# A change to a kernel

A Trainium2 kernel in raw Bass. Each change is traced through the code before it is run; then its result is given, and at the end why.

## The inputs

From the reference program:

~~~python
D_MODEL = 1024
BATCH = 1
SEQ = 1024
DEPTH = 2
N_HEADS_A = 8
HEAD_DIM_A = 64
ROPE_DIM_A = HEAD_DIM_A // 4
DILATED_BRANCHES = ((128, 1), (512, 4), (2048, 16))
MLA_HEADS = 8
MLA_NOPE = 64
MLA_ROPE = 32
MLA_V = 64
MLA_Q_RANK = 256
MLA_KV_RANK = 128
ROPE_THETA = 500000.0
Q_BLOCK = 128
MIX_A = N_HEADS_A * HEAD_DIM_A
MIX_B = MLA_HEADS * MLA_V
ATTN_IN = 3 * MIX_A + MLA_Q_RANK + MLA_KV_RANK + MLA_ROPE
D_INNER = 2 * D_MODEL
SSD_HEADDIM = 64
SSD_HEADS = D_INNER // SSD_HEADDIM
SSD_GROUPS = 4
D_STATE = 128
D_CONV = 4
CHUNK = 256
XBC_DIM = D_INNER + 2 * SSD_GROUPS * D_STATE
SSD_IN = D_INNER + XBC_DIM + SSD_HEADS
N_GROUPS = 4
EXPERTS_PER_GROUP = 8
N_EXPERTS = N_GROUPS * EXPERTS_PER_GROUP
TOP_K_IN_GROUP = 2
D_EXPERT = 512
MOE_BLOCK = 128
NORM_EPS = 1e-6
kernel_name = 'hybrid_dilated_mla_ssd_hmoe'
~~~

The reference program's inputs, by name, type and shape:

~~~text
x: float32 [1, 1024, 1024]
positions: int32 [1, 1024]
attn_norm: float32 [1, 1024]
w_in_attn: float32 [1, 1024, 1952]
mla_q_norm: float32 [1, 256]
w_uq: float32 [1, 256, 768]
mla_kv_norm: float32 [1, 128]
w_ukv: float32 [1, 128, 1024]
w_out_attn: float32 [1, 1024, 1024]
ssd_norm: float32 [1, 1024]
w_in_ssd: float32 [1, 1024, 5152]
conv_w: float32 [1, 4, 3072]
conv_b: float32 [1, 3072]
dt_bias: float32 [1, 32]
a_log: float32 [1, 32]
d_skip: float32 [1, 32]
gate_norm: float32 [1, 2048]
w_out_ssd: float32 [1, 2048, 1024]
moe_norm: float32 [2, 1024]
w_group: float32 [2, 1024, 4]
b_group: float32 [2, 4]
w_router: float32 [2, 1024, 32]
b_router: float32 [2, 32]
w_gate: float32 [2, 32, 1024, 512]
w_up: float32 [2, 32, 1024, 512]
w_down: float32 [2, 32, 512, 1024]
final_norm: float32 [1024]
~~~

## The kernel

This version passes the check below. Parts that the changes do not touch are left out, as marked.

~~~python
import math
from contextlib import ExitStack
import numpy as np
import concourse.bass as bass
from concourse import mybir
F32 = mybir.dt.float32
I32 = mybir.dt.int32
F32R = mybir.dt.float32r
ALU = mybir.AluOpType
ACT = mybir.ActivationFunctionType
AX = mybir.AxisListType
P = 128
D = 1024
S = 1024
NT = S // P
ND = D // P
# ... lines 17 to 19 left out
HA, DH, ROPE_A = 8, 64, 16
HB, NOPE, ROPE_B, DV = 8, 64, 32, 64
KB = NOPE + ROPE_B
# ... lines 23 to 29 left out
XBC = DI + 2 * G * N
SSD_IN = DI + XBC + HS
CONV = 4
NG, EPG, NE, DE = 4, 8, 32, 512
# ... lines 34 to 39 stand in the diff
BLOCK_OF = (0,) * 4 + (1,) * 4 + (0, 0, 1, 1)
V_ATTN, V_MOE, V_SSD = 0, ND, 3 * ND
V_QN = 4 * ND
# ... lines 43 to 53 left out
C_STRICT = C_UPPER + P
C_ROTA = C_STRICT + P
C_ROTB = C_ROTA + P
# ... lines 57 to 63 stand in the diff
C_BLK = C_GDESC + NG
NC_ = C_BLK + (NBLK - NE)
def constants():
    c = np.zeros((P, NC_), np.float32)
    c[:, C_ID:C_ID + P] = np.eye(P)
    q = np.arange(P)[:, None]
    dist = q + (S - P) - np.arange(S)[None, :]
    many = sum(((dist >= 0) & (dist <= w) & (dist % d == 0)).astype(np.float64) for w, d in BRANCHES)
    c[:, C_MASKA:C_MASKA + S] = np.where(many > 0, np.log(np.maximum(many, 1)), NEG)
    c[:, C_MASKB:C_MASKB + S] = np.where(dist >= 0, 0.0, NEG)
    i = np.arange(P)[None, :]
    c[:, C_UPPER:C_UPPER + P] = q <= i
    c[:, C_STRICT:C_STRICT + P] = q < i
    def rotation(size, starts, half):
        r = np.zeros((size, size), np.float32)
# ... lines 79 to 81 left out
                r[s + n, s + half + n] = 1.0
        return r
    c[:, C_ROTA:C_ROTA + P] = rotation(P, (0, DH), ROPE_A // 2)
# ... lines 85 to 91 stand in the diff
        c[s:s + ROPE_A, C_FA] = np.tile(frequencies(ROPE_A), 2)
    c[:ROPE_B, C_FB] = np.tile(frequencies(ROPE_B), 2)
    c[:, C_DESC:C_DESC + EPG] = EPG - np.arange(EPG)
    c[:, C_GDESC:C_GDESC + NG] = NG - np.arange(NG)
    c[:, C_BLK:C_BLK + NBLK - NE] = np.arange(NBLK - NE)
    return c
PRIMED = 4
class Stage:
# ... lines 100 to 103 left out
    def sb(self, name, shape, dt=F32):
        return self.ctx.enter_context(self.nc.sbuf_tensor(f"{self.name}_{name}", shape, dt))
    def ps(self, name, shape, dt=F32):
        return self.ctx.enter_context(self.nc.psum_tensor(f"{self.name}_{name}", shape, dt))
    def sem(self, name, primed=True):
        s = self.nc.alloc_semaphore(f"{self.name}_{name}")
        self.sems.append(s)
        if primed:
            self.loop_sems.append(s)
        return s
# ... lines 114 to 133 left out
    def __init__(self, eng, sem, base=0):
        self.eng, self.sem, self.base, self.n = eng, sem, base, 0
# ... lines 136 to 139 left out
def load_stage(nc, K, A):
    with Stage(nc, "load") as st:
# ... lines 142 to 144 left out
        block = st.ctx.enter_context(nc.Block())
        @block.sync
        def _(sp):
            sp.dma_start(pos[:, :], A["positions"].partition_broadcast(P)).then_inc(loaded, 16)
            sp.dma_start(K.consts[:, :], A["consts"]).then_inc(loaded, 16)
            sp.dma_start(K.vecs[:, :], A["vecs"]).then_inc(loaded, 16)
            sp.dma_start(K.X[:, :, :], A["x"].rearrange("(t p) d -> p t d", p=P)).then_inc(loaded, 16)
# ... lines 152 to 174 left out
        def _(act):
            for n, (size, c, s) in enumerate(((P, K.cosA, K.sinA), (KB, K.cosB, K.sinB))):
                act.wait_ge(angle, n + 1)
                nc.scalar.activation(s[0:size, :], r[2 * n][0:size, :], ACT.Sin)
                nc.scalar.activation(c[0:size, :], r[2 * n + 1][0:size, :], ACT.Sin).then_inc(sine, 1)
def norm_stage(nc, K, gain, name, hn_dram=None, final=None, prefetch=None, split=False):
    with Stage(nc, name) as st:
        loaded, squares, mean, root, rstd_ok = (st.sem(n) for n in ("loaded", "squares", "mean", "root", "rstd_ok"))
        rows, turned, kept, lowered = (st.sem(n) for n in ("rows", "turned", "kept", "lowered"))
        squares_act, high_ok = st.sem("squares_act"), st.sem("high_ready")
        stored = [st.sem(f"stored{a}") for a in range(2)]
# ... lines 186 to 191 left out
        block = st.ctx.enter_context(nc.Block())
        @block.vector
        def _(dve):
# ... lines 195 to 205 left out
            nc.vector.tensor_scalar(ss[:, :], ss[:, :], 1.0 / D, EPS, ALU.mult, ALU.add).then_inc(mean, 1)
# ... lines 207 to 210 left out
            for t in range(NT):
                if final is not None:
                    dve.wait_ge(rows, t + 1)
# ... lines 214 to 228 left out
        def _(act):
# ... lines 230 to 232 left out
            for t in range(NT // 2, NT):
                if t >= NT // 2 + 2:
                    act.wait_ge(squares_act, t - NT // 2 - 1)
                nc.scalar.activation(junk_act[:, t % 2, :], K.X[:, t, :], ACT.Square, accum_out=ss[:, t:t + 1]).then_inc(squares_act, 1)
# ... lines 237 to 239 left out
            for t in range(NT):
                if t >= 2:
                    if final is None:
                        act.wait_ge(turned, t - 1)
                    if final is not None or hn_dram is not None:
                        act.wait_ge(stored[t % 2], 16 * (t // 2))
                nc.scalar.activation(hn[t % 2][:, :], K.X[:, t, :], ACT.Copy, scale=rstd[:, t:t + 1]).then_inc(rows, 1)
# ... lines 247 to 252 left out
        def _(pe):
            if final is not None:
                return
            for t in range(NT):
                pe.wait_ge(rows, t + 1)
                if t >= 2:
                    pe.wait_ge(kept, t - 1)
                for j in range(ND):
                    last = nc.tensor.transpose(tp[t % 2][:, j, :], hn[t % 2][:, j * P:(j + 1) * P], K.ident)
                last.then_inc(turned, 1)
        @block.sync
        def _(sp):
            if final is not None:
                sp.dma_start(gf[:, :], final.partition_broadcast(P)).then_inc(loaded, 16)
            dram = K.out if final is not None else hn_dram
            if dram is None:
                return
            for t in range(NT):
                sp.wait_ge(kept if final is not None else rows, t + 1)
                sp.dma_start(dram[t * P:(t + 1) * P, :], hn[t % 2][:, :]).then_inc(stored[t % 2], 16)
            if prefetch is not None:
                prefetch(sp)
            for a in range(2):
                sp.wait_ge(stored[a], 16 * (NT // 2))
            sp.nop()
def qk_stage(nc, K, A):
    with Stage(nc, "qk") as st:
        SETS = range(2)
        w = [st.sb(f"w{s}", [P, ND, P]) for s in SETS]
        raw, t1, res = ([K.B2[:, 2 * n + s, :] for s in SETS] for n in range(3))
        prj = [st.ps(f"prj{s}", [P, S]) for s in SETS]
# ... lines 284 to 302 stand in the diff
                for s in SETS:
                    sp.wait_ge(pd[s], i + PRIMED)
                    sp.dma_start(w[s][:, :, :], win[:, :, bass.ds(i * P + s * MIX_A, P)]).then_inc(wl[s], 16)
# ... lines 306 to 324 left out
        def _(act):
            with act.Fori(0, HA // 2) as i:
                for s in SETS:
                    act.wait_ge(pd[s], i + 1 + PRIMED)
                    act.wait_ge(ro[s], i * 4 + PRIMED)
                    nc.scalar.activation(raw[s], prj[s][:, :], ACT.Copy,
                                         scale=DH ** -0.5 if s == 0 else 1.0).then_inc(rd[s], 1)
                for s in SETS:
                    act.wait_ge(ro[s], i * 4 + 4 + PRIMED)
                    act.dma_start(dst[s][bass.ds(i, 1)].rearrange("a p n -> p (a n)"), res[s]).then_inc(st_[s], 16)
            for s in SETS:
                act.wait_ge(st_[s], 16 * (HA // 2) + PRIMED)
            act.nop()
        @block.vector
        def _(dve):
            with dve.Fori(0, HA // 2) as i:
                for s in SETS:
                    dve.wait_ge(rd[s], i + 1 + PRIMED)
                    nc.vector.tensor_tensor(t1[s], raw[s], K.cosA[:, :], ALU.mult).then_inc(ro[s], 1)
                    dve.wait_ge(td[s], i + 1 + PRIMED)
                    dve.wait_ge(st_[s], i * 16 + PRIMED)
                    nc.vector.tensor_tensor(res[s], rot[s][:, :], K.sinA[:, :], ALU.mult).then_inc(ro[s], 1)
                    dve.wait_ge(ro[s], i * 4 + 2 + PRIMED)
                    nc.vector.tensor_tensor(res[s], res[s], t1[s], ALU.add).then_inc(ro[s], 2)
# ... lines 349 to 360 left out
        block = st.ctx.enter_context(nc.Block())
        win = A["w_in_attn"].rearrange("(k p) n -> p k n", p=P)
        @block.sync
        def _(sp):
            sp.dma_start(wv[:, :, :], win[:, :, 2 * MIX_A:3 * MIX_A]).then_inc(loaded, 16)
            sp.dma_start(wl[:, :, :], win[:, :, 3 * MIX_A:ATTN_IN]).then_inc(loaded2, 16)
# ... lines 367 to 392 left out
        def _(act):
            for t in range(NT):
                act.wait_ge(vdone, t + 1)
                nc.scalar.activation(K.B3[:, t, 0:MIX_A], pv[t % 2][:, :], ACT.Copy).then_inc(vkept, 1)
                act.wait_ge(ldone, t + 1)
                if t >= 2:
                    act.wait_ge(td, t - 1)
                nc.scalar.activation(low[t % 2][:, :], pl[t % 2][:, :], ACT.Copy).then_inc(lkept, 1)
                act.wait_ge(sq, 4 * t + 4)
                nc.scalar.activation(rstd[:, 2 * t:2 * t + 2], ss[:, 2 * t:2 * t + 2], ACT.Sqrt).then_inc(root, 1)
# ... lines 403 to 425 left out
def mla_stage(nc, K, A):
    with Stage(nc, "mla") as st:
# ... lines 428 to 434 left out
        stored = [st.sem(f"stored{a}") for a in range(2)]
        kstored = [st.sem(f"k_stored{a}") for a in range(2)]
        block = st.ctx.enter_context(nc.Block())
        @block.sync
        def _(sp):
            sp.dma_start(wq[:, :, :], A["w_uq"].rearrange("(k p) n -> p k n", p=P)).then_inc(loaded, 16)
            sp.dma_start(wkv[:, :, :], A["w_ukv"].rearrange("p (h n) -> p h n", h=HB)).then_inc(loaded, 16)
            for n in range(HB + 1):
# ... lines 443 to 447 left out
                sp.dma_start(K.QB[n - 1, :, :], res[n % 2][:, :]).then_inc(stored[n % 2], 16)
# ... lines 449 to 451 left out
            for a in range(2):
                sp.wait_ge(stored[a], 16 * (HB // 2))
# ... lines 454 to 456 left out
        def _(pe):
            pe.wait_ge(loaded, 32)
            for n in range(HB + 1):
                rows = ROPE_B if n == 0 else KB
# ... lines 461 to 501 left out
        def _(dve):
            for n in range(HB + 1):
                rows, a = ROPE_B if n == 0 else KB, n % 2
                dve.wait_ge(raw_ok, n + 1)
                nc.vector.tensor_tensor(t1[a][0:rows, :], raw[a][0:rows, :], K.cosB[0:rows, :], ALU.mult).then_inc(ro, 1)
# ... lines 507 to 509 left out
                if n >= 3:
                    dve.wait_ge(stored[n % 2], 16 * ((n - 1) // 2))
                nc.vector.tensor_tensor(res[a][0:rows, :], rot[0:rows, :], K.sinB[0:rows, :], ALU.mult).then_inc(ro, 1)
                dve.wait_ge(ro, 4 * n + 2)
                nc.vector.tensor_tensor(res[a][0:rows, :], res[a][0:rows, :], t1[a][0:rows, :], ALU.add).then_inc(ro, 2)
def attention_stage(nc, K, name, rows, q_dram, k_dram, mask, first_head, paired, early_dma=None):
# ... lines 516 to 518 left out
    with Stage(nc, name) as st:
        rows = 2 * DH if paired else rows
# ... lines 521 to 525 left out
        mx, nmx, den, rden, spare = (st.sb(n, [P, 2]) for n in ("mx", "nmx", "den", "rden", "spare"))
# ... lines 527 to 532 left out
        zeroed = st.sem("zeroed", primed=False)
        block = st.primed_block()
# ... lines 535 to 552 left out
        def _(pool):
            for a in range(2):
                if paired:
                    nc.gpsimd.memset(q[a][(1 - a) * DH:(2 - a) * DH, :], 0.0).then_inc(zeroed, 1)
        @block.tensor
        def _(pe):
            if paired:
                pe.wait_ge(zeroed, 2)
# ... lines 561 to 667 left out
def out_stage(nc, K, A):
    with Stage(nc, "out") as st:
        oT = [st.sb(f"oT{a}", [P, ND, P]) for a in range(2)]
        tp = [st.ps(f"tp{a}", [P, ND, P]) for a in range(2)]
        py = [st.ps(f"py{a}", [P, D]) for a in range(2)]
        turned, kept, done, added = (st.sem(n) for n in ("turned", "kept", "done", "added"))
        block = st.ctx.enter_context(nc.Block())
        @block.tensor
        def _(pe):
# ... lines 677 to 684 left out
            for t in range(NT):
# ... lines 686 to 688 left out
                if t >= 2:
                    pe.wait_ge(added, t - 1)
# ... lines 691 to 696 left out
        def _(act):
            for t in range(NT):
                act.wait_ge(turned, t + 1)
                if t >= 2:
                    act.wait_ge(done, t - 1)
                nc.scalar.activation(oT[t % 2][:, :, :], tp[t % 2][:, :, :], ACT.Copy).then_inc(kept, 1)
        @block.vector
        def _(dve):
            for t in range(NT):
                dve.wait_ge(done, t + 1)
                nc.vector.tensor_tensor(K.X[:, t, :], K.X[:, t, :], py[t % 2][:, :], ALU.add).then_inc(added, 1)
def attention_layer(nc, K, A):
    with Stage(nc, "attn_layer") as outer:
        ctx, K.wo_loaded = outer.ctx, outer.sem("wo_loaded")
        def sb(name, shape):
            return ctx.enter_context(nc.sbuf_tensor(name, shape, F32))
        K.B2, K.B3, K.B1 = (sb(n, [P, ND, S]) for n in ("B2", "B3", "B1"))
        with ExitStack() as early:
            def tmp(name, shape):
                return early.enter_context(nc.sbuf_tensor(name, shape, F32))
# ... lines 717 to 729 left out
def gate_stage(nc, K, A):
    with Stage(nc, "gate") as st:
# ... lines 732 to 745 left out
        block = st.primed_block()
# ... lines 747 to 751 left out
        def _(sp):
            sp.dma_start(wdt[:, :, :], win[:, :, DI + XBC:SSD_IN]).then_inc(dt_loaded, 16)
            with sp.Fori(0, ROUNDS) as i:
                for a in range(2):
                    for q in range(Q):
                        sp.wait_ge(low_ok, i * (2 * Q) + (a * Q + q - 1) + PRIMED)
                        sp.dma_start(raw[q % 2][:, :, :], win[:, 2 * q:2 * q + 2, bass.ds((i * 2 + a) * HALF, HALF)]).then_inc(raw_loaded[q % 2], 16)
# ... lines 759 to 794 left out
        def _(act):
# ... lines 796 to 800 left out
            with act.Fori(0, ROUNDS) as i:
                for n in range(PER):
# ... lines 803 to 807 left out
                    act.dma_start(K.Z[t * P:(t + 1) * P, bass.ds((i * 2 + a) * HALF, HALF)], z[n % 2][:, :]).then_inc(z_stored[n % 2], 16)
# ... lines 809 to 853 left out
def conv_stage(nc, K, A):
    LEFT = CONV - 1
    with Stage(nc, "conv") as st:
# ... lines 857 to 863 left out
        w_loaded, high_ok, low_ok, tap_loaded, done, u_ok, steps, c_ok, stored = ([st.sem(f"{n}{a}") for a in range(2)] for n in (
            "w_loaded", "w_high_ready", "w_low_ready", "tap_loaded", "done", "u_ready", "steps", "c_ready", "stored"))
        padded = st.sem("padded")
        block = st.primed_block()
# ... lines 868 to 870 left out
        def _(sp):
            with sp.Fori(0, ROUNDS) as i:
                for a in range(2):
                    sp.wait_ge(low_ok[a], i + PRIMED)
                    sp.dma_start(raw[a][:, :, :], win[:, :, bass.ds((i * 2 + a) * P + DI, P)]).then_inc(w_loaded[a], 16)
                    sp.wait_ge(c_ok[a], i + PRIMED)
                    sp.dma_start(tap[a][:, :], A["conv"][bass.ds(i * 2 + a, 1)].rearrange("a p n -> p (a n)")).then_inc(tap_loaded[a], 16)
        @block.tensor
        def _(pe):
            with pe.Fori(0, ROUNDS) as i:
                for a in range(2):
                    pe.wait_ge(low_ok[a], i + 1 + PRIMED)
                    pe.wait_ge(u_ok[a], i + PRIMED)
                    for h in range(2):
                        cols = slice(h * HALF, (h + 1) * HALF)
                        for k in range(ND):
                            last = split_product(nc, prj[a][:, cols], (wh[a][:, k, :], wl[a][:, k, :]),
                                                 (K.HH[:, k, cols], K.HL[:, k, cols]), k == 0, k == ND - 1)
                    last.then_inc(done[a], 1)
        @block.gpsimd
        def _(pool):
            with pool.Fori(0, ROUNDS) as i:
                for a in range(2):
                    pool.wait_ge(w_loaded[a], i * 16 + 16 + PRIMED)
                    pool.wait_ge(done[a], i + PRIMED)
                    nc.gpsimd.tensor_tensor(wh[a][:, :, :], raw[a][:, :, :], K.ones[:, 0:ND].unsqueeze(2).to_broadcast([P, ND, P]), ALU.mult).then_inc(high_ok[a], 1)
                    pool.wait_ge(high_ok[a], i + 1 + PRIMED)
                    nc.gpsimd.tensor_tensor(wl[a][:, :, :], raw[a][:, :, :], bits(wh[a][:, :, :]), ALU.subtract).then_inc(low_ok[a], 1)
# ... lines 899 to 915 left out
        def _(act):
            act.wait_ge(padded, 1 + PRIMED)
            with act.Fori(0, ROUNDS) as i:
# ... lines 919 to 921 left out
                def silu(a):
                    act.wait_ge(steps[a], i * CONV + CONV + PRIMED)
                    act.wait_ge(stored[a], i * 16 + PRIMED)
                    nc.scalar.activation(c[a][:, :], acc[a][:, :], ACT.Silu, bias=tap[a][:, CONV:CONV + 1]).then_inc(c_ok[a], 1)
                    act.wait_ge(c_ok[a], i + 1 + PRIMED)
                    act.dma_start(K.XC[bass.ds(i * 2 + a, 1)].rearrange("a p n -> p (a n)"), c[a][:, :]).then_inc(stored[a], 16)
# ... lines 928 to 931 left out
            for a in range(2):
                act.wait_ge(stored[a], ROUNDS * 16 + PRIMED)
            act.nop()
def scan_stage(nc, K, A, early_dma):
    GW = HG * HD
    with Stage(nc, "scan") as st:
        PAR = range(2)
        RING = 4
# ... lines 940 to 951 left out
        pr, px, pyi, py, pst = st.ps("pr", [P, HG, P]), st.ps("px", [P, GW]), st.ps("pyi", [P, GW]), st.ps("py", [P, GW]), st.ps("pst", [P, GW])
        loaded, y_stored = [st.sem(f"loaded{a}") for a in range(RING)], [st.sem(f"y_stored{a}") for a in range(RING)]
# ... lines 954 to 959 left out
        block = st.primed_block()
# ... lines 961 to 967 left out
        def _(sp):
            early_dma(sp)
            with sp.Fori(0, G) as i:
                base = i * NT
                for c in range(NT):
                    a, tok = c % RING, slice(c * P, (c + 1) * P)
                    sp.wait_ge(y_done, before(base, c, RING) + PRIMED)
                    sp.wait_ge(gated, before(base, c, RING) + PRIMED)
                    sp.dma_start(xT[a][:, :, :], K.XC[bass.ds(i * (GW // P), GW // P), :, tok].rearrange("k p n -> p k n")).then_inc(loaded[a], 16)
                    for buf, first in ((bT, DI // P), (cT, DI // P + G)):
                        sp.dma_start(buf[a][:, :], K.XC[bass.ds(i + first, 1), :, tok].rearrange("k p n -> p (k n)")).then_inc(loaded[a], 16)
                    sp.dma_start(z[a][:, :], K.Z[tok, bass.ds(i * GW, GW)]).then_inc(loaded[a], 16)
        def arrived(eng, i, c):
            eng.wait_ge(loaded[c % RING], i * (NT // RING * 64) + (c // RING + 1) * 64 + PRIMED)
        @block.tensor
        def _(pe):
            with pe.Fori(0, G) as i:
# ... lines 985 to 1001 left out
                def back(c):
# ... lines 1003 to 1005 left out
                    nc.tensor.matmul(pyi[:, :], cT[c % RING][:, :], state[:, :], start=True, stop=True).then_inc(yi_done, 1)
# ... lines 1007 to 1022 left out
        def _(act):
            with act.Fori(0, G) as i:
                base = i * NT
                def squares(c):
# ... lines 1027 to 1032 left out
                    act.dma_start(K.YS[c * P:(c + 1) * P, bass.ds(i * GW, GW)], y[r][:, :]).then_inc(y_stored[r], 16)
# ... lines 1034 to 1047 left out
            for r in range(RING):
                act.wait_ge(y_stored[r], G * NT // RING * 16 + PRIMED)
            act.nop()
        @block.vector
        def _(dve):
            V = nc.vector
            with dve.Fori(0, G) as i:
# ... lines 1055 to 1068 left out
                def back(c):
# ... lines 1070 to 1089 left out
                V.tensor_copy(H[:, :, :, :], K.heads[:, :, :, bass.ds(i * HG, HG)]).then_inc(heads_ok, 1)
# ... lines 1091 to 1103 left out
        def _(pool):
            Q = nc.gpsimd
            with pool.Fori(0, G) as i:
                base = i * NT
                def tail(c):
# ... lines 1109 to 1115 left out
                    pool.wait_ge(y_stored[c % RING], i * (NT // RING * 16) + (c // RING) * 16 + PRIMED)
                    pool.wait_ge(ss_ok, before(base, c, RING) + PRIMED)
                    arrived(pool, i, c)
                    Q.tensor_tensor(y[c % RING][:, :], xsk[a][:, :], z[c % RING][:, :], ALU.mult).then_inc(gated, 1)
# ... lines 1120 to 1134 left out
def ssd_out_stage(nc, K, A):
# ... lines 1136 to 1138 left out
    with Stage(nc, "sout") as st:
# ... lines 1140 to 1145 left out
        py = [st.ps(f"py{a}", [P, D]) for a in range(2)]
        mean, root, rstd_ok, scaled, turned, kept, high_ok, low_ok, w_high, w_low, done, added = (st.sem(n) for n in (
# ... lines 1148 to 1150 left out
        block = st.ctx.enter_context(nc.Block())
        @block.sync
        def _(sp):
            for n in range(ITEMS):
                half, t = n // NT, n % NT
                if n >= 2:
                    sp.wait_ge(turned, n - 1)
                sp.dma_start(y[n % 2][:, :, :].rearrange("p g n -> p (g n)"),
                             K.YS[t * P:(t + 1) * P, half * NK * P:(half + 1) * NK * P]).then_inc(y_loaded[n % 2], 16)
                if n == 2:
                    sp.wait_ge(w_low, NK)
                    sp.dma_start(w[:, :, :], A["w_out_ssd"][NK * P:, :].rearrange("(k p) n -> p k n", p=P)).then_inc(loaded, 16)
# ... lines 1163 to 1179 left out
        def _(dve):
# ... lines 1181 to 1186 left out
            def add(n):
                t = n % NT
                dve.wait_ge(done, n + 1)
                if n >= NT:
                    dve.wait_ge(added, n - NT + 1)
                V.tensor_tensor(K.X[:, t, :], K.X[:, t, :], py[n % 2][:, :], ALU.add).then_inc(added, 1)
# ... lines 1193 to 1218 left out
        def _(pe):
            def turn(n):
# ... lines 1221 to 1223 left out
                rows = y[n % 2][:, :, :].rearrange("p g n -> p (g n)")
# ... lines 1225 to 1228 left out
            for n in range(ITEMS):
# ... lines 1230 to 1233 left out
                if n >= 2:
                    pe.wait_ge(added, n - 1)
# ... lines 1236 to 1244 left out
def ssd_layer(nc, K, A):
    with Stage(nc, "ssd_layer") as outer:
        ctx, K.wo_loaded = outer.ctx, outer.sem("wo_loaded")
        def sb(name, shape):
            return ctx.enter_context(nc.sbuf_tensor(name, shape, F32))
        K.heads, K.ss = sb("heads", [P, 7, NT, HS]), sb("gate_ss", [P, NT, G])
# ... lines 1251 to 1255 left out
        K.w_out = sb("w_out", [P, DI // P // 2, D])
# ... lines 1257 to 1260 left out
def router_stage(nc, K, A, layer, M):
    C, T2 = K.consts, 2 * NT
    with Stage(nc, f"route{layer}") as st:
# ... lines 1264 to 1266 left out
        pick = st.sb("pick", [P, NT, EPG, NG])
        ing, et = st.sb("ing", [P, NT, EPG]), st.sb("et", [P, NT, EPG])
        oh = [st.sb(f"oh{k}", [P, NT, EPG]) for k in range(2)]
        choice = st.sb("choice", [P, 2, NT, NE])
        both = st.sb("both", [P, NT, NE])
        before = st.sb("before", [P, NT + 1, NE])
        cum = st.sb("cum", [P, NT, NE])
        prod = st.sb("prod", [P, 2, NT, NE])
        rank, extra, where, expert, start = (st.sb(n, [P, T2]) for n in ("rank", "extra", "where", "expert", "start"))
        more = st.sb("more", [P, NE])
        upto = [st.sb(f"upto{a}", [P, NE]) for a in range(2)]
# ... lines 1278 to 1283 stand in the diff
        logits, chain, expin, expd, masked, counted, onehot, placed = (st.sem(n) for n in (
            "logits", "chain", "exp_in", "exp_done", "chosen", "counted", "one_hot", "placed"))
        block = st.ctx.enter_context(nc.Block())
        @block.tensor
        def _(pe):
            pe.wait_ge(M.wr_loaded, 16)
            for t in range(NT):
                for k in range(ND):
                    last = nc.tensor.matmul(plg[:, t, :], K.B1[:, k, t * P:(t + 1) * P], M.wr[:, k, :], start=(k == 0), stop=(k == ND - 1))
            last.then_inc(logits, 1)
            pe.wait_ge(masked, 1)
            nc.tensor.matmul(pcum[:, 0, :, :], K.strict, both[:, :, :], start=True, stop=True)
            nc.tensor.matmul(pcum[:, 1, :, :], K.ones, both[:, :, :], start=True, stop=True).then_inc(counted, 1)
            for n in range(T2):
                pe.wait_ge(onehot, 2 * n + 2)
                nc.tensor.matmul(ptab[:, :], row1[n % 2][:, :], col1[n % 2][:, :], start=(n == 0), stop=(n == T2 - 1)).then_inc(placed, 1)
        @block.scalar
        def _(act):
            act.wait_ge(expin, 1)
            nc.scalar.activation(gt[:, :, :], gt[:, :, :], ACT.Exp).then_inc(expd, 1)
            act.wait_ge(expin, 2)
            nc.scalar.activation(ex[:, :], ex[:, :], ACT.Exp).then_inc(expd, 1)
        @block.vector
        def _(dve):
# ... lines 1308 to 1354 left out
            while d < NE:
                step(V.tensor_copy(upto[1 - a][:, 0:d], upto[a][:, 0:d]))
                step(V.tensor_tensor(upto[1 - a][:, d:], upto[a][:, d:], upto[a][:, 0:NE - d], ALU.add))
# ... lines 1358 to 1364 left out
            step(V.tensor_reduce(rank[:, :], pflat, AX.X, ALU.add))
            for out, row in ((expert, C[:, C_IOTA:C_IOTA + NE]), (start, first[:, :])):
                step(V.tensor_tensor(pflat, flat, row.unsqueeze(1).to_broadcast([P, T2, NE]), ALU.mult))
                step(V.tensor_reduce(out[:, :], pflat, AX.X, ALU.add))
            whole(extra[:, :], rank[:, :], P)
            step(V.scalar_tensor_tensor(out=rank[:, :], in0=extra[:, :], scalar=-float(P), in1=rank[:, :], op0=ALU.mult, op1=ALU.add))
            step(V.tensor_tensor(start[:, :], start[:, :], extra[:, :], ALU.add))
            step(V.scalar_tensor_tensor(out=start[:, :], in0=start[:, :], scalar=float(NE - 1), in1=expert[:, :], op0=ALU.add, op1=ALU.subtract))
# ... lines 1373 to 1380 stand in the diff
            step(V.tensor_reduce(planf[:, 1 + NE:], owner[:, :, :], AX.X, ALU.add))
            step(V.tensor_scalar(planf[:, 1 + NE:], planf[:, 1 + NE:], float(NE - 1), None, ALU.min))
            step(V.tensor_scalar(planf[:, 0:1], total[:, NE - 1:NE], 1.0, None, ALU.add))
            whole(planf[:, 0:1], planf[:, 0:1], 2)
            step(V.tensor_scalar(planf[:, 0:1], planf[:, 0:1], float(NE // 2 - 1), None, ALU.add))
            step(V.tensor_copy(M.plan[:, :], planf[:, :]))
            for n in range(T2):
# ... lines 1388 to 1398 stand in the diff
    PIECES, AHEAD = 12, 3
# ... lines 1400 to 1407 stand in the diff
        hh, hl = ([st.sb(f"{n}{a}", [P, FK, P], F32R) for a in range(2)] for n in ("h_high", "h_low"))
        y = [st.sb(f"y{a}", [P, D]) for a in range(2)]
        pg, pu = st.ps("pg", [P, DE]), st.ps("pu", [P, DE])
        px, ph = st.ps("px", [P, FK, P]), st.ps("ph", [P, FK, P])
        py = [st.ps(f"py{a}", [P, D]) for a in range(2)]
        w_high, w_low, w_used = (st.sem(n) for n in ("w_high_ready", "w_low_ready", "w_used"))
        x_turned, x_high, x_low = (st.sem(n) for n in ("x_turned", "x_high_ready", "x_low_ready"))
# ... lines 1415 to 1421 stand in the diff
        def ahead(i, c):
            return (i, c + AHEAD) if c + AHEAD < PIECES else (i + 1, c + AHEAD - PIECES)
        @block.sync
        def _(sp):
            n = rounds_less_one(sp)
            def expert(b):
                return sp.value_load(M.plan[0:1, bass.ds(b + 1, 1)], min_val=0, max_val=NE - 1)
            def load(i, c, e):
                j = c % RAW_SLOTS
                sp.wait_ge(w_low, i * PIECES + (c - RAW_SLOTS + 1) + PRIMED)
                sp.dma_start(M.place(c), M.piece(c, e)).then_inc(M.raw_loaded[j], 16)
            with sp.Fori(0, n) as i:
                e = [expert(i * 2), expert(i * 2 + 1)]
                for c in range(RAW_SLOTS, PIECES):
                    load(i, c, e[BLOCK_OF[c]])
                e = [expert(i * 2 + 2), expert(i * 2 + 3)]
                for c in range(RAW_SLOTS):
                    load(i + 1, c, e[BLOCK_OF[c]])
            e = [expert(n * 2), expert(n * 2 + 1)]
# ... lines 1441 to 1443 left out
        def _(pool):
            n = rounds_less_one(pool)
            def gather(b, a, done):
                nc.gpsimd.tensor_copy(pick[a][:, :], M.tokens[:, bass.ds(b, 1)]).then_inc(picked[a], 1)
# ... lines 1448 to 1454 stand in the diff
                for a in range(2):
# ... lines 1456 to 1461 stand in the diff
            def turn_x(i, a, half):
                seq = 2 * a + half
                pe.wait_ge(gathered[a], i * 16 + 16)
                pe.wait_ge(x_low, i * 4 + seq + PRIMED)
                for j in range(FK):
                    c = (half * FK + j) * P
                    last = nc.tensor.transpose(px[:, j, :], xg[a][:, c:c + P], K.ident)
# ... lines 1469 to 1477 left out
            def down(i, c, a, half):
                j = c % SPLIT_SLOTS
                h, l = (w[j][:, :].rearrange("p (k n) -> p k n", n=D) for w in (wh, wl))
                pe.wait_ge(w_low, i * PIECES + c + 1 + PRIMED)
                for k in range(FK // 2):
                    kk = half * (FK // 2) + k
                    for cols in (slice(0, HALF), slice(HALF, D)):
# ... lines 1485 to 1493 left out
            def round_(i, more):
# ... lines 1495 to 1516 left out
                pe.wait_ge(y_kept, i * 2 - 1 + PRIMED)
# ... lines 1518 to 1523 left out
                pe.wait_ge(y_kept, i * 2 + PRIMED)
# ... lines 1525 to 1527 left out
                for half in range(2):
                    turn_x(0, a, half)
            with pe.Fori(0, n) as i:
# ... lines 1531 to 1537 stand in the diff
            def high(i, c):
                j = c % RAW_SLOTS
                act.wait_ge(M.raw_loaded[j], i * (PIECES // RAW_SLOTS * 16) + (c // RAW_SLOTS + 1) * 16)
                act.wait_ge(w_used, i * PIECES + (c - SPLIT_SLOTS + 1) + PRIMED)
                nc.scalar.activation(wh[c % SPLIT_SLOTS][:, :], M.raw[j][:, :], ACT.Copy).then_inc(w_high, 1)
# ... lines 1543 to 1549 left out
                nc.scalar.activation(xh[a][:, half * FK:(half + 1) * FK, :], px[:, :, :], ACT.Copy).then_inc(x_high, 1)
            def keep_h(i, a):
                act.wait_ge(h_turned, i * 2 + a + 1 + PRIMED)
                act.wait_ge(w_used, i * PIECES + (2 * a - 2) + PRIMED)
# ... lines 1554 to 1563 stand in the diff
                        high(*ahead(i, c))
                then(0)
                then(1)
                silu(i, 0)
# ... lines 1568 to 1599 left out
        def _(dve):
            n = rounds_less_one(dve)
            def low(i, c):
                j = c % SPLIT_SLOTS
                dve.wait_ge(w_high, i * PIECES + c + 1 + PRIMED)
                nc.vector.tensor_tensor(wl[j][:, :], M.raw[c % RAW_SLOTS][:, :], bits(wh[j][:, :]), ALU.subtract).then_inc(w_low, 1)
# ... lines 1606 to 1648 left out
                for half in range(2):
                    low_x(0, a, half)
            with dve.Fori(0, n) as i:
# ... lines 1652 to 1679 stand in the diff
        squares, squares_act, mean, root, rstd_ok = (st.sem(n) for n in ("squares", "squares_act", "mean", "root", "rstd_ok"))
        rows, turned, kept, spread, gain_ok = (st.sem(n) for n in ("rows", "turned", "kept", "gain_spread", "gain_ready"))
        stored = [st.sem(f"stored{a}") for a in range(2)]
        junk, junk_act = st.sb("junk", [P, D]), st.sb("junk_act", [P, D])
        ss, rstd = st.sb("ss", [P, NT]), st.sb("rstd", [P, NT])
        gf = st.sb("gf", [P, D])
        hn = [st.sb(f"hn{a}", [P, D]) for a in range(2)]
        pf = st.ps("pf", [P, D])
        tp = [st.ps(f"tp{a}", [P, ND, P]) for a in range(2)]
        block = st.ctx.enter_context(nc.Block())
        @block.vector
        def _(dve):
            for t in range(NT // 2):
                if t:
                    dve.wait_ge(squares, t)
                nc.vector.tensor_tensor_reduce(junk[:, :], K.X[:, t, :], K.X[:, t, :], 1.0, 0.0, ALU.mult,
# ... lines 1696 to 1698 left out
            nc.vector.tensor_scalar(ss[:, :], ss[:, :], 1.0 / D, EPS, ALU.mult, ALU.add).then_inc(mean, 1)
# ... lines 1700 to 1703 left out
            for t in range(NT):
                if t >= 2:
                    dve.wait_ge(turned, t - 1)
                    dve.wait_ge(stored[t % 2], 16 * (t // 2))
                nc.vector.scalar_tensor_tensor(out=hn[t % 2][:, :], in0=K.X[:, t, :], scalar=rstd[:, t:t + 1], in1=gf[:, :],
                                               op0=ALU.mult, op1=ALU.mult).then_inc(rows, 1)
        @block.scalar
        def _(act):
            for t in range(NT // 2, NT):
                if t > NT // 2:
                    act.wait_ge(squares_act, t - NT // 2)
                nc.scalar.activation(junk_act[:, :], K.X[:, t, :], ACT.Square, accum_out=ss[:, t:t + 1]).then_inc(squares_act, 1)
            act.wait_ge(spread, 1)
            nc.scalar.activation(gf[:, :], pf[:, :], ACT.Copy).then_inc(gain_ok, 1)
            act.wait_ge(mean, 1)
            nc.scalar.activation(ss[:, :], ss[:, :], ACT.Sqrt).then_inc(root, 1)
            for t in range(NT):
                act.wait_ge(turned, t + 1)
                nc.scalar.activation(K.B1[:, :, t * P:(t + 1) * P], tp[t % 2][:, :, :], ACT.Copy).then_inc(kept, 1)
        @block.tensor
        def _(pe):
            for k in range(ND):
                last = nc.tensor.matmul(pf[:, k * P:(k + 1) * P], K.vecs[:, gain + k:gain + k + 1].to_broadcast([P, P]), K.ident,
                                        start=True, stop=True)
            last.then_inc(spread, 1)
            for t in range(NT):
                pe.wait_ge(rows, t + 1)
                if t >= 2:
                    pe.wait_ge(kept, t - 1)
                for j in range(ND):
                    last = nc.tensor.transpose(tp[t % 2][:, j, :], hn[t % 2][:, j * P:(j + 1) * P], K.ident)
                last.then_inc(turned, 1)
        @block.sync
        def _(sp):
            for t in range(NT):
                sp.wait_ge(rows, t + 1)
                sp.dma_start(K.HN[t * P:(t + 1) * P, :], hn[t % 2][:, :]).then_inc(stored[t % 2], 16)
            prefetch(sp)
            for a in range(2):
                sp.wait_ge(stored[a], 16 * (NT // 2))
            sp.nop()
def moe_layer(nc, K, A, layer):
    M = Names()
# ... lines 1747 to 1754 stand in the diff
            k = w.shape[2] // 2
            return w[bass.ds(e, 1), :, c % 2 * k:(c % 2 + 1) * k, :].rearrange("a p k n -> p (a k) n")
        def place(c):
            return M.raw[c % RAW_SLOTS][:, :].rearrange("p (k n) -> p k n", n=D if KIND_OF[c] == 'down' else DE)
        M.piece, M.place = piece, place
        def first_weights(sp):
            sp.dma_start(M.wr[:, :, :], A["w_route"][layer].rearrange("(k p) n -> p k n", p=P)).then_inc(M.wr_loaded, 16)
            for c in range(RAW_SLOTS):
                sp.dma_start(place(c), piece(c, BLOCK_OF[c])).then_inc(M.raw_loaded[c], 16)
        M.wr_loaded = st.sem("wr_loaded")
        with ExitStack() as early:
            M.wr = early.enter_context(nc.sbuf_tensor(f"moe_wr{layer}", [P, ND, NL], F32))
            K.B1 = early.enter_context(nc.sbuf_tensor(f"moe_hT{layer}", [P, ND, S], F32))
            moe_norm_stage(nc, K, A, V_MOE + layer * ND, f"norm_m{layer}", first_weights)
            router_stage(nc, K, A, layer, M)
        expert_stage(nc, K, A, layer, M)
        combine_stage(nc, K, layer, M)
def program(nc, A, out):
    K = Names()
    K.out = out
    K.QA = nc.dram_tensor("QA", (HA, DH, S), F32).ap()
    K.KA = nc.dram_tensor("KA", (HA, DH, S), F32).ap()
    K.QB = nc.dram_tensor("QB_", (HB, KB, S), F32).ap()
    K.KB = nc.dram_tensor("KB_", (HB, KB, S), F32).ap()
# ... lines 1779 to 1785 stand in the diff
        K.X, K.consts, K.vecs = sb("X", [P, NT, D]), sb("consts", [P, NC_]), sb("vecs", [P, NV])
        c = K.consts
        K.ident, K.rotA, K.rotB = c[:, C_ID:C_ID + P], c[:, C_ROTA:C_ROTA + P], c[:, C_ROTB:C_ROTB + KB]
        K.maskA, K.maskB = c[:, C_MASKA:C_MASKA + S], c[:, C_MASKB:C_MASKB + S]
        K.upper, K.strict, K.ones = (c[:, n:n + P] for n in (C_UPPER, C_STRICT, C_ONES))
# ... lines 1791 to 1795 left out
def arrange(inputs):
    a = {k: np.asarray(v) for k, v in inputs.items()}
    def columns(v):
        return v.reshape(-1, P).T
    def rows(v):
        return np.broadcast_to(v.reshape(1, -1), (P, v.size))
    vecs = [columns(a["attn_norm"][0]), columns(a["moe_norm"][0]), columns(a["moe_norm"][1]), columns(a["ssd_norm"][0]),
            columns(a["mla_q_norm"][0]), columns(a["mla_kv_norm"][0]), columns(a["gate_norm"][0])]
    for layer in range(2):
        vecs += [rows(a["b_group"][layer]), rows(a["b_router"][layer])]
    vecs += [rows(a["dt_bias"][0]), rows(a["a_log"][0]), rows(a["d_skip"][0])]
# ... lines 1807 to 1833 left out
~~~

## The check

Each version is built for the chip and then run in the instruction-level simulator with its race detector on. The run must end, and the outputs must be finite and agree with the reference within bounds. A version can fail by a data race, a semaphore race, a deadlock, NaN or inf, wrong values, a read of memory that it has not written, or a refusal by the build. The simulator fills memory that was never written with NaN and refuses most reads of bytes that still belong to an earlier tile.

## Change 1, to the kernel above

~~~diff
--- before.py
+++ after.py
@@ -34,6 +34,7 @@
 NL = NG + NE
 NBLK = NE + 2 * S // P
 MAGIC = 1.5 * 2.0 ** 23
+NO_ROW = 8191
 PIECE = D * DE // P // 2
 RAW_SLOTS, SPLIT_SLOTS = 6, 4
 KIND_OF = ('gate', 'gate', 'up', 'up') * 2 + ('down',) * 4
@@ -57,7 +58,7 @@
 C_ONES = C_ROTB + KB
 C_IOTA = C_ONES + P
 C_TOK = C_IOTA + P
-C_FA = C_TOK + NT
+C_FA = C_TOK + 2 * NT
 C_FB = C_FA + 1
 C_DESC = C_FB + 1
 C_GDESC = C_DESC + EPG
@@ -85,7 +86,7 @@
     c[:KB, C_ROTB:C_ROTB + KB] = rotation(KB, (0,), ROPE_B // 2)
     c[:, C_ONES:C_ONES + P] = 1.0
     c[:, C_IOTA:C_IOTA + P] = i
-    c[:, C_TOK:C_TOK + NT] = q + P * np.arange(NT)[None, :]
+    c[:, C_TOK:C_TOK + 2 * NT] = q + P * np.arange(2 * NT)[None, :] + 1
     def frequencies(rot):
         return (np.float32(THETA) ** (-np.arange(0, rot, 2, dtype=np.float32) / np.float32(rot))).astype(np.float32)
     for s in (0, DH):
@@ -284,19 +285,9 @@
         rot = [st.ps(f"rot{s}", [P, S]) for s in SETS]
         wl, pd, rd, td, ro, st_ = ([st.sem(f"{n}{s}") for s in SETS] for n in
                                    ("w_loaded", "projected", "raw_ready", "turned", "rope_steps", "stored"))
-        zeroed, filled = st.sem("zeroed"), st.sem("filled", primed=False)
         block = st.primed_block()
         win = A["w_in_attn"].rearrange("(k p) n -> p k n", p=P)
         dst = [x.rearrange("(i a) r n -> i (a r) n", a=2) for x in (K.QA, K.KA)]
-        zeros = K.B2[:, 6, :]
-        @block.gpsimd
-        def _(pool):
-            nc.gpsimd.memset(zeros, 0.0).then_inc(zeroed, 1)
-            pool.wait_ge(zeroed, 1 + PRIMED)
-            for b in range(NE, NBLK):
-                pool.dma_start(K.Y[b * P:(b + 1) * P, :], zeros).then_inc(filled, 16)
-            pool.wait_ge(filled, 16 * (NBLK - NE))
-            pool.nop()
         @block.sync
         def _(sp):
             with sp.Fori(0, HA // 2) as i:
@@ -1278,6 +1269,7 @@
         first = st.sb("first", [P, NE])
         owner = st.sb("owner", [P, NBLK - NE, NE])
         planf = st.sb("planf", [P, 1 + NBLK])
+        late, second = st.sb("late", [P, NBLK]), st.sb("second", [P, NBLK])
         row1 = [st.sb(f"row1{a}", [P, P]) for a in range(2)]
         col1 = [st.sb(f"col1{a}", [P, NBLK]) for a in range(2)]
         plg, pcum, ptab = st.ps("plg", [P, NT, NL]), st.ps("pcum", [P, 2, NT, NE]), st.ps("ptab", [P, NBLK])
@@ -1373,8 +1365,6 @@
             step(V.tensor_scalar(extra[:, :], extra[:, :], 0.0, None, ALU.is_gt))
             step(V.tensor_tensor(start[:, :], start[:, :], extra[:, :], ALU.mult))
             step(V.tensor_tensor(where[:, :], expert[:, :], start[:, :], ALU.add))
-            step(V.scalar_tensor_tensor(out=expert[:, :], in0=where[:, :], scalar=float(P), in1=rank[:, :], op0=ALU.mult, op1=ALU.add))
-            step(V.tensor_copy(M.slot[:, :], expert[:, :]))
             step(V.tensor_copy(planf[:, 1:1 + NE], C[:, C_IOTA:C_IOTA + NE]))
             shape = [P, NBLK - NE, NE]
             step(V.tensor_tensor(owner[:, :, :], over(total[:, :], shape, 1), over(C[:, C_BLK:C_BLK + NBLK - NE], shape, 2), ALU.is_le))
@@ -1388,11 +1378,16 @@
                 if n >= 2:
                     dve.wait_ge(placed, n - 1)
                 V.tensor_scalar(row1[n % 2][:, :], C[:, C_IOTA:C_IOTA + P], rank[:, n:n + 1], None, ALU.is_equal).then_inc(onehot, 1)
-                V.tensor_scalar(col1[n % 2][:, :], C[:, C_IOTA:C_IOTA + NBLK], where[:, n:n + 1], C[:, C_TOK + n % NT:C_TOK + n % NT + 1],
+                V.tensor_scalar(col1[n % 2][:, :], C[:, C_IOTA:C_IOTA + NBLK], where[:, n:n + 1], C[:, C_TOK + n:C_TOK + n + 1],
                                 ALU.is_equal, ALU.mult).then_inc(onehot, 1)
-            step(V.memset(M.tokens[:, NBLK:], 0))
+            step(V.memset(M.tokens[:, NBLK:], NO_ROW))
             dve.wait_ge(placed, T2)
-            step(V.tensor_copy(M.tokens[:, 0:NBLK], ptab[:, :]))
+            step(V.tensor_scalar(late[:, :], ptab[:, :], 0.0, float(NO_ROW + 1), ALU.is_equal, ALU.mult))
+            step(V.scalar_tensor_tensor(out=late[:, :], in0=ptab[:, :], scalar=-1.0, in1=late[:, :], op0=ALU.add, op1=ALU.add))
+            step(V.tensor_copy(M.rows[:, :], late[:, :]))
+            step(V.tensor_scalar(second[:, :], ptab[:, :], float(S), -float(S), ALU.is_gt, ALU.mult))
+            step(V.tensor_tensor(late[:, :], late[:, :], second[:, :], ALU.add))
+            step(V.tensor_copy(M.tokens[:, 0:NBLK], late[:, :]))
 def expert_stage(nc, K, A, layer, M):
     Y = K.Y
     FK = DE // P
@@ -1400,8 +1395,8 @@
     HALF_K = ND // 2
     with Stage(nc, f"moe{layer}") as st:
         wh, wl = ([st.sb(f"{n}{j}", [P, PIECE], F32R) for j in range(SPLIT_SLOTS)] for n in ("w_high", "w_low"))
-        pick = [st.sb(f"pick{a}", [P, 1], I32) for a in range(2)]
-        spare = st.sb("spare", [P, 2], I32)
+        pick, back = ([st.sb(f"{n}{a}", [P, 1], I32) for a in range(2)] for n in ("pick", "back"))
+        spare = st.sb("spare", [P, 4], I32)
         xg = [st.sb(f"xg{a}", [P, D]) for a in range(2)]
         xh, xl = ([st.sb(f"{n}{a}", [P, ND, P], F32R) for a in range(2)] for n in ("x_high", "x_low"))
         sg, hid = st.sb("sg", [P, DE]), st.sb("hid", [P, DE])
@@ -1415,7 +1410,9 @@
         h_turned, h_high, h_low = (st.sem(n) for n in ("h_turned", "h_high_ready", "h_low_ready"))
         silu_done, hid_ok, y_kept = (st.sem(n) for n in ("silu_done", "hidden", "y_kept"))
         gathered = [st.sem(f"gathered{a}", primed=False) for a in range(2)]
-        picked, stored = ([st.sem(f"{n}{a}") for a in range(2)] for n in ("picked", "stored"))
+        stored = [st.sem(f"stored{a}", primed=False) for a in range(2)]
+        picked, ready = ([st.sem(f"{n}{a}") for a in range(2)] for n in ("picked", "back_ready"))
+        cleared = st.sem("cleared", primed=False)
         block = st.primed_block()
         def rounds_less_one(eng):
             return eng.value_load(M.plan[0:1, 0:1], min_val=NE // 2 - 1, max_val=NBLK // 2 - 1)
@@ -1448,7 +1445,22 @@
                 pool.wait_ge(picked[a], done + 1 + PRIMED)
                 nc.gpsimd.tensor_tensor(spare[:, a:a + 1], pick[a][:, :], pick[a][:, :], ALU.add)
                 nc.gpsimd.indirect_dma_start(out=xg[a][:, :], out_offset=None, in_=K.HN[:, :],
-                                             in_offset=bass.IndirectOffsetOnAxis(ap=pick[a][:, :], axis=0)).then_inc(gathered[a], 16)
+                                             in_offset=bass.IndirectOffsetOnAxis(ap=pick[a][:, :], axis=0),
+                                             bounds_check=S - 1, oob_is_err=False).then_inc(gathered[a], 16)
+            def scatter(i, a):
+                pool.wait_ge(stored[a], i * 16 + 16)
+                nc.gpsimd.tensor_copy(back[a][:, :], M.rows[:, bass.ds(i * 2 + a, 1)]).then_inc(ready[a], 1)
+                pool.wait_ge(ready[a], i + 1 + PRIMED)
+                pool.wait_ge(y_kept, i * 2 + a + 1 + PRIMED)
+                nc.gpsimd.tensor_tensor(spare[:, 2 + a:3 + a], back[a][:, :], back[a][:, :], ALU.add)
+                nc.gpsimd.indirect_dma_start(out=Y[:, :], out_offset=bass.IndirectOffsetOnAxis(ap=back[a][:, :], axis=0),
+                                             in_=y[a][:, :], in_offset=None, bounds_check=2 * S - 1, oob_is_err=False).then_inc(stored[a], 16)
+            nc.gpsimd.memset(spare[:, :], 0).then_inc(cleared, 1)
+            for a in range(2):
+                nc.gpsimd.memset(xg[a][:, :], 0.0).then_inc(cleared, 1)
+            pool.wait_ge(cleared, 3)
+            for a in range(2):
+                pool.dma_start(K.unused[a * P:(a + 1) * P, :], spare[:, :]).then_inc(stored[a], 16)
             for a in range(2):
                 gather(a, a, 0)
             with pool.Fori(0, n) as i:
@@ -1456,6 +1468,10 @@
                     pool.wait_ge(gathered[a], i * 16 + 16)
                     pool.wait_ge(x_turned, i * 4 + 2 * (a + 1) + PRIMED)
                     gather(i * 2 + (2 + a), a, i + 1)
+                for a in range(2):
+                    scatter(i, a)
+            for a in range(2):
+                scatter(n, a)
         @block.tensor
         def _(pe):
             n = rounds_less_one(pe)
@@ -1531,7 +1547,7 @@
                 round_(i, True)
             round_(n, False)
             for a in range(2):
-                pe.wait_ge(stored[a], n * 16 + 16 + PRIMED)
+                pe.wait_ge(stored[a], n * 16 + 32)
         @block.scalar
         def _(act):
             n = rounds_less_one(act)
@@ -1554,10 +1570,8 @@
                 nc.scalar.activation(hh[a][:, :, :], ph[:, :, :], ACT.Copy).then_inc(h_high, 1)
             def keep_y(i, a):
                 act.wait_ge(w_used, i * PIECES + (2 * a + 10) + PRIMED)
-                act.wait_ge(stored[a], i * 16 + PRIMED)
+                act.wait_ge(stored[a], i * 16 + 16)
                 nc.scalar.activation(y[a][:, :], py[a][:, :], ACT.Copy).then_inc(y_kept, 1)
-                act.wait_ge(y_kept, i * 2 + a + 1 + PRIMED)
-                act.dma_start(Y[bass.ds((i * 2 + a) * P, P), :], y[a][:, :]).then_inc(stored[a], 16)
             def round_(i, more):
                 def then(c):
                     if more or c + AHEAD < PIECES:
@@ -1652,28 +1666,28 @@
                 round_(i, True)
             round_(n, False)
 def combine_stage(nc, K, layer, M):
+    RING = 4
     with Stage(nc, f"comb{layer}") as st:
-        rows = [[st.sb(f"rows{k}{a}", [P, D]) for a in range(2)] for k in range(2)]
-        got = [[st.sem(f"got{k}{a}") for a in range(2)] for k in range(2)]
+        rows = [[st.sb(f"rows{k}{a}", [P, D]) for a in range(RING)] for k in range(2)]
+        got = [[st.sem(f"got{k}{a}") for a in range(RING)] for k in range(2)]
         added = [st.sem(f"added{k}") for k in range(2)]
         block = st.ctx.enter_context(nc.Block())
-        @block.gpsimd
-        def _(pool):
+        @block.sync
+        def _(sp):
             for t in range(NT):
                 for k in range(2):
-                    if t >= 2:
-                        pool.wait_ge(added[k], t - 1)
-                    c = k * NT + t
-                    nc.gpsimd.indirect_dma_start(out=rows[k][t % 2][:, :], out_offset=None, in_=K.Y[:, :],
-                                                 in_offset=bass.IndirectOffsetOnAxis(ap=M.slot[:, c:c + 1], axis=0)).then_inc(got[k][t % 2], 16)
+                    if t >= RING:
+                        sp.wait_ge(added[k], t - RING + 1)
+                    r = k * S + t * P
+                    sp.dma_start(rows[k][t % RING][:, :], K.Y[r:r + P, :]).then_inc(got[k][t % RING], 16)
         @block.vector
         def _(dve):
             for t in range(NT):
                 for k in range(2):
-                    dve.wait_ge(got[k][t % 2], 16 * (t // 2 + 1))
+                    dve.wait_ge(got[k][t % RING], 16 * (t // RING + 1))
                     if k:
                         dve.wait_ge(added[0], t + 1)
-                    nc.vector.scalar_tensor_tensor(out=K.X[:, t, :], in0=rows[k][t % 2][:, :], scalar=M.weight[:, k, t:t + 1],
+                    nc.vector.scalar_tensor_tensor(out=K.X[:, t, :], in0=rows[k][t % RING][:, :], scalar=M.weight[:, k, t:t + 1],
                                                    in1=K.X[:, t, :], op0=ALU.mult, op1=ALU.add).then_inc(added[k], 1)
 def moe_norm_stage(nc, K, A, gain, name, prefetch):
     with Stage(nc, name) as st:
@@ -1747,8 +1761,9 @@
     with Stage(nc, f"moes{layer}") as st:
         M.raw = [st.sb(f"raw{j}", [P, PIECE]) for j in range(RAW_SLOTS)]
         M.raw_loaded = [st.sem(f"raw_loaded{j}") for j in range(RAW_SLOTS)]
-        M.weight, M.slot = st.sb("weight", [P, 2, NT]), st.sb("slot", [P, 2 * NT], I32)
-        M.plan, M.tokens = st.sb("plan", [P, 1 + NBLK], I32), st.sb("tokens", [P, NBLK + 2], I32)
+        M.weight = st.sb("weight", [P, 2, NT])
+        M.plan = st.sb("plan", [P, 1 + NBLK], I32)
+        M.tokens, M.rows = st.sb("tokens", [P, NBLK + 2], I32), st.sb("rows", [P, NBLK], I32)
         source = {kind: A[f"w_{kind}"][layer].rearrange("e (k p) n -> e p k n", p=P) for kind in ("gate", "up", "down")}
         def piece(c, e):
             w = source[KIND_OF[c]]
@@ -1779,7 +1794,8 @@
     K.HN = nc.dram_tensor("HN", (S, D), F32).ap()
     K.Z, K.YS = (nc.dram_tensor(n, (S, DI), F32).ap() for n in ("Z", "YS"))
     K.XC = nc.dram_tensor("XC", (XBC // P, P, S), F32).ap()
-    K.Y = nc.dram_tensor("Y", (NBLK * P, D), F32).ap()
+    K.unused = nc.dram_tensor("unused", (2 * P, 4), I32).ap()
+    K.Y = nc.dram_tensor("Y", (2 * S, D), F32).ap()
     with ExitStack() as ctx:
         def sb(name, shape):
             return ctx.enter_context(nc.sbuf_tensor(name, shape, F32))
~~~

### Trace

1. Hunks in the diff's order.
 - Constants: `NO_ROW = 8191`. `C_TOK` widens from NT to 2·NT columns and its values gain +1.
 - qk_stage: the Pool block that zero-filled `K.Y`, and the semaphores `zeroed` and `filled`, go away.
 - router_stage: adds `late` and `second`, drops `M.slot`, and makes `col1` take column `C_TOK + n`. Tokens and rows are now decoded from `ptab`.
 - expert_stage: adds `back`, widens `spare` to [P,4], makes `stored` unprimed, and adds `ready` and `cleared`. The gather becomes bounded, and Pool gains a `scatter`, memsets and two plain DMAs of `spare` into `K.unused`.
 - PE's final wait and `keep_y` change their counts, and the ACT store is gone.
 - combine_stage: plain loads on SP with a ring of 4.
 - moe_layer and program: `M.rows`, `K.unused`, and `K.Y` of shape (2S, D).

2. Constants. Does any column collide? `C_FA = C_TOK + 2 * NT` moves with the width, and later names are chained from `C_FA`. The row index is q + 128n + 1 for n in 0..15, so 1 to 2048. `choice` is [P, 2, NT, NE], so flat n = k·NT + t, and the value minus 1 is k·S + t·P + q. That matches `r = k * S + t * P` in combine.

3. Removed qk block. Does any wait remain on `zeroed` or `filled`? Both were declared on the deleted line, and the printed qk waits name other semaphores. `K.Y` is no longer pre-zeroed, so every row read must come from a scatter. Each of the 2048 (token, choice) pairs has one slot by `where` and `rank`, so each row 0..2047 appears once in `ptab`. Combine reads exactly those rows.

4. Decode. An empty slot has `ptab` = 0: `late` = 8192, then 0 − 1 + 8192 = 8191, and `second` = 0, so rows = tokens = 8191. A slot holding 1 gives row 0, token 0. A slot holding 1024 is not `is_gt` 1024, so token 1023. A slot holding 1025 gives row 1024, then −1024, token 0. A slot holding 2048 gives row 2047, token 1023. Each of the new VectorE instructions has at most one PSUM tensor input (`ptab`), as the Trainium skill's PSUM page requires. `ptab` is read after `placed` reaches T2 = 16, and the new instructions are chained by `step`. The values are right.

5. Block ranges. `n` is at most NBLK//2 − 1 = 23, so `scatter(n, a)` reads column at most 47 of `M.rows`, which has NBLK = 48. The loop's gathers reach column 2n + 1, at most 47. Bounds are S − 1 for the gather and 2S − 1 for the scatter, so 8191 is skipped in both. `xg` is memset before the first gather, so skipped rows are zero at first and stale but finite later. No unwritten read here.

6. `stored` counts. It starts at 0, and the dummy DMA brings each `stored[a]` to 16. `keep_y(0, a)` waits for 16. `scatter(0, a)` waits for 16 and raises it to 32. For i = 5, `keep_y` waits for 96, which is the dummy plus scatters 0..4, so `y[a]` is no longer being read. The last `scatter(n, a)` brings it to 16 + 16(n + 1) = n·16 + 32, which is PE's final wait. Only one DMA per semaphore is in flight at a time, so partial increments cannot satisfy a later wait.

7. Can Pool block the pipeline? Trip i issues the gathers for round i + 1 after `x_turned` reaches i·4 + 2 or 4. Those turns belong to round i's inputs and do not need the scatter of round i. The scatter then waits for `y_kept` at 2i + a + 1, and `keep_y(i, a)` needs only scatter i − 1. No cycle shows in the printed lines; PE's round order is partly left out.

8. The start-up on Pool, line by line. `memset(spare[:, :], 0)` and two `memset(xg[a])` each increment `cleared`, and `pool.wait_ge(cleared, 3)` covers all three before any DMA. So the write of `spare` precedes the DMAs' reads. Next, for a = 0 and a = 1:
 `pool.dma_start(K.unused[a * P:(a + 1) * P, :], spare[:, :]).then_inc(stored[a], 16)`.
 Each reads all four columns of `spare` in all 128 partitions, asynchronously.

9. What does Pool do directly after? `gather(0, 0, 0)`: `tensor_copy(pick[0])` increments `picked[0]`, then `pool.wait_ge(picked[a], done + 1 + PRIMED)`, then `nc.gpsimd.tensor_tensor(spare[:, a:a + 1], pick[a][:, :], pick[a][:, :], ALU.add)`. This writes column 0 of `spare`. Does anything order that write after the dummy DMAs have read column 0? The wait before it is on `picked[0]`, raised by Pool's own copy. No `stored` wait stands between the `dma_start` lines and this instruction.

10. Could issue order on the Pool queue close it? The Trainium skill's DMA page says the ordering an author has is the completion semaphore, and that the SDMA engines move the bytes after Pool has built descriptors. A later Pool instruction is therefore free to write `spare` while the DMA still reads. `stored[0]` and `stored[1]` are the completions, and on Pool they are first awaited in `scatter(0, a)`, after both start-up gathers.

11. The second gather repeats it: `gather(1, 1, 0)` writes `spare[:, 1:2]`, again behind `picked[1]` alone. So there are four unordered pairs: two DMA reads against two writes. The data that lands in `K.unused` is never consumed, so values cannot suffer, but the accesses overlap in SBUF bytes and nothing orders them. This happens on every run, in each MoE layer.

12. Later writes of columns 2 and 3 in `scatter` come after `stored[a]` ≥ 16. `scatter(0, 0)` waits on `stored[0]` only, while the a = 1 dummy also reads column 2; that is a weaker copy of the same fault.

13. Combine. `rows[k][t % 4]` is reloaded at t = 4 after `added[k]` ≥ 1, the add of t = 0. `got[k][t % RING]` counts 16·(t // 4 + 1). Each slot semaphore has one DMA in flight, because the reload waits for the consuming add. The plain loads of `K.Y` come after the expert stage, whose PE waits for the final scatter counts.

14. Weighing. Token arithmetic, `stored` counts, bounds, the pipeline and combine hold on the printed lines. The fault met first, and on every schedule, is in expert_stage's start-up: `tensor_tensor` writes columns of `spare` with the two `K.unused` DMAs still entitled to read them, behind only a `picked` wait. The race detector is expected to report this as a write against an unfinished DMA read. The forecast is a data race.

Verdict before the run: it fails with a data race (chance of passing: 14 in 100).

### Result

The version failed with a data race.

~~~text
RaceCondition: Single-core race (core 0)
WRITE(moe0_spare) without proper synchronization with prior op READ(moe0_spare) that updates moe0_stored1 to 16, but this WRITE only waited on moe0_stored1 >= 0. The prior op is SDMA packets on SWDGE queue 0 (qPoolDynamic) engines 0,1,2,3,4,5,6,7,8,9,10,11,12,13,14,15 (#1 on engine 0).
Prior Instruction I-4537 :  PL DMACopy out=[dt.int32@unused_set+512:[[4, 128], [1, 4]]] in=[dt.int32@moe0_spare_set:[[4, 128], [1, 4]]] queue=qPoolDynamic mode=Copy oob_is_err=True cce_op=AluOpType.bypass single_packet=False ant_dge_precooked=False  update:S[moe0_stored1]+=16
Current Instruction I-4540 :  PL TensorTensor wait:S[moe0_picked0]>=5 out=[dt.int32@moe0_spare_set:[[4, 128], [1, 1]]] in=[dt.int32@moe0_pick0_set:[[1, 128], [1, 1]], dt.int32@moe0_pick0_set:[[1, 128], [1, 1]]] op=AluOpType.add 
~~~

## Trying a fix

Steps 9 to 11 found it: `I-4537` is the second `K.unused` DMA, raising `moe0_stored1` to 16, and `I-4540` is the first gather's `spare` write, behind only `moe0_picked0` >= 5. Pool must await both `stored` counts before any gather, which also covers step 12.

~~~diff
--- before.py
+++ after.py
@@ -1463,4 +1463,6 @@
                 pool.dma_start(K.unused[a * P:(a + 1) * P, :], spare[:, :]).then_inc(stored[a], 16)
             for a in range(2):
+                pool.wait_ge(stored[a], 16)
+            for a in range(2):
                 gather(a, a, 0)
             with pool.Fori(0, n) as i:
~~~

Both DMAs have finished reading `spare` before the first gather writes it, so all the start-up pairs and the column 2 case close. The waits need only the DMAs already issued, so no cycle arises, and no count changes. The remaining risk is a hidden fault later: two scatters into `K.Y` can be in flight together, and a detector that took each as writing all of `K.Y` would object. Their real rows are disjoint, so a pass is likely. Chance of passing: 80 in 100.

The patched version passed the check.

The run confirms that with both waits in place no race is reported and the later `K.Y` scatters pass too; the patched version was not run on a chip. It cures the fault, and gives up overlap between the two `K.unused` DMAs and the start-up gathers.

"Pool must await both `stored` counts before any gather" is too strong: only the `spare` write needs that order, and a source tile of the DMAs' own would also do.

## Why change 1 failed

The rule that decides the case is on the Trainium skill's DMA page: the order that an author has is the completion semaphore, so Pool's queue order does not hold a later write back behind a DMA's read.

Before the change the same `tensor_tensor` stood in `gather`, but no printed line had a DMA read `spare`; the change added that reader.

On a chip the overlap is real, but no printed line reads `K.unused`, and the DMAs serve to raise `stored`. Either value of column 0 is therefore harmless to the outputs, and only the checker objects.

The trace in hindsight. The forecast was right, by the reported cause. Steps 8 to 10 decided it; step 11's four pairs include the one named.

Step 7, "`keep_y(i, a)` needs only scatter i − 1", is false: it also waits on `w_used`, and for i = 0 the `stored` wait is met by the start-up DMA.

Step 12, "waits on `stored[0]` only", is false: `scatter(0, 0)` also waits on `ready[0]` and `y_kept`, and Pool has by then waited on `gathered[1]`, whose DMA was issued after both dummies. Within one ring a later packet's write comes after an earlier packet's read, so on every ring that the gather shares with the a = 1 dummy that wait already puts the dummy's read first, and "a weaker copy of the same fault" is not borne out. Whether the checker would flag that pair alone was not run. In the patched version both dummies are complete before either gather starts, so the pair is ordered.

Step 7 leaned on left-out PE lines; the patched version's pass settles that doubt for the simulator.

To carry over. When a DMA is added, even one that only raises a semaphore, check every later write to its source tile, even a scratch tile whose values nobody uses. Each must be ordered after the DMA's read, for example by a wait on its completion or by a chain of waits that implies the read is over; or give the DMA a tile of its own.
